# A change to a kernel

A Trainium2 kernel in raw Bass. Each change is traced through the code before it is run; then its result is given, and at the end why.

## The inputs

From the reference program:

~~~python
D_MODEL = 2048
BATCH = 1
SEQ = 256
DEPTH = 1
A_HEADS = 16
A_HEAD_DIM = 128
IDX_HEADS = 16
IDX_DIM = 64
INDEX_TOPK_MAX = 256
B_HEADS = 16
Q_LORA = 512
KV_LORA = 512
QK_NOPE = 128
QK_ROPE = 64
V_HEAD = 128
ROPE_THETA = 10000.0
D_FF = 5632
CONV_W = 3
PLE_DIM = 256
N_BRANCH = 2
Q_BLOCK = 128
DEEPNORM_ALPHA = (2.0 * DEPTH) ** 0.25
DEEPNORM_BETA = (8.0 * DEPTH) ** -0.25
LN_EPS = 1e-5
RMS_EPS = 1e-6
NEG = -1e30
SPLITS = (
    A_HEADS * A_HEAD_DIM,
    A_HEAD_DIM,
    A_HEAD_DIM,
    IDX_HEADS * IDX_DIM,
    IDX_DIM,
    IDX_HEADS,
    Q_LORA,
    KV_LORA,
    QK_ROPE,
    N_BRANCH * D_MODEL,
)
D_IN = sum(SPLITS)
kernel_name = "hybrid_dsa_mla_convffn_deepnorm_block"
_drawn_inputs = setup_inputs
def setup_inputs(seed: int = 0) -> dict:
    key = jax.random.key(seed)
    ks = jax.random.split(key, 24)
    f32 = jnp.float32
    nrm = lambda k, shape, fan_in, gain=1.0: jax.random.normal(k, shape, f32) * (gain * fan_in ** -0.5)
    L = DEPTH
    return {
        'x': jax.random.normal(ks[0], (BATCH, SEQ, D_MODEL), f32),
        'p': jax.random.normal(ks[1], (DEPTH, BATCH, SEQ, PLE_DIM), f32),
        'w_in': nrm(ks[2], (L, D_MODEL, D_IN), D_MODEL),
        'q_a_norm': 1.0 + 0.02 * jax.random.normal(ks[3], (L, Q_LORA), f32),
        'kv_a_norm': 1.0 + 0.02 * jax.random.normal(ks[4], (L, KV_LORA), f32),
        'w_uq': nrm(ks[5], (L, Q_LORA, B_HEADS, QK_NOPE + QK_ROPE), Q_LORA),
        'w_uk': nrm(ks[6], (L, KV_LORA, B_HEADS, QK_NOPE), KV_LORA),
        'w_uv': nrm(ks[7], (L, KV_LORA, B_HEADS, V_HEAD), KV_LORA),
        'w_branch_a': nrm(ks[8], (L, A_HEADS * A_HEAD_DIM, D_MODEL), A_HEADS * A_HEAD_DIM),
        'w_branch_b': nrm(ks[9], (L, B_HEADS * V_HEAD, D_MODEL), B_HEADS * V_HEAD),
        'w_o': nrm(ks[10], (L, D_MODEL, D_MODEL), D_MODEL, DEEPNORM_BETA),
        'ln1_g': 1.0 + 0.02 * jax.random.normal(ks[11], (L, D_MODEL), f32),
        'ln1_b': 0.02 * jax.random.normal(ks[12], (L, D_MODEL), f32),
        'w_up': nrm(ks[13], (L, D_MODEL, 2 * D_FF), D_MODEL),
        'conv_w': nrm(ks[14], (L, CONV_W, 2 * D_FF), CONV_W),
        'conv_b': 0.02 * jax.random.normal(ks[15], (L, 2 * D_FF), f32),
        'w_down': nrm(ks[16], (L, D_FF, D_MODEL), D_FF, DEEPNORM_BETA),
        'w_pg': nrm(ks[17], (L, D_MODEL, D_MODEL), D_MODEL),
        'b_pg': 0.02 * jax.random.normal(ks[18], (L, D_MODEL), f32),
        'w_pe': nrm(ks[19], (L, PLE_DIM, D_MODEL), PLE_DIM),
        'ln2_g': 1.0 + 0.02 * jax.random.normal(ks[20], (L, D_MODEL), f32),
        'ln2_b': 0.02 * jax.random.normal(ks[21], (L, D_MODEL), f32),
    }
def setup_inputs(seed=0):
    import zlib
    import numpy as np
    out = dict(_drawn_inputs(seed))
    spreads = {}
    factors = {'q_a_norm': 8.0,
     'kv_a_norm': 8.0,
     'ln1_g': 3.007,
     'ln1_b': 2.985,
     'conv_b': 7.559,
     'b_pg': 64.0,
     'ln2_g': 8.28,
     'ln2_b': 7.958}
    for name, (base, spread) in spreads.items():
        noise = np.random.default_rng([zlib.crc32(name.encode()), seed]).standard_normal(out[name].shape)
        drawn = base * np.exp(spread * noise) if base else spread * noise
        out[name] = __import__('jax').numpy.asarray(drawn.astype(out[name].dtype))
    for name, factor in factors.items():
        out[name] = (out[name] * factor).astype(out[name].dtype)
    return out
~~~

## The kernel

This version passes the check below. Parts that the changes do not touch are left out, as marked.

~~~python
from contextlib import ExitStack
import numpy as np
import concourse.bass as bass
from concourse import mybir
F32 = mybir.dt.float32
F32R = mybir.dt.float32r
ALU = mybir.AluOpType
ACT = mybir.ActivationFunctionType
AX_X = mybir.AxisListType.X
P = 128
S = 256
D = 2048
HEADS = 16
HD = 128
ROPE = 64
LORA = 512
TOPK = 64
FF = 5632
PLE = 256
ALPHA = 2.0 ** 0.25
LN_EPS = 1e-5
RMS_EPS = 1e-6
NEG = -1e30
SCALE_A = HD ** -0.5
SCALE_B = (HD + ROPE) ** -0.5
RING = 4
TURNS = (2, 3)
AHEAD = 3
BLK = 8
UNIT = BLK * P
DT = D // P
FT = FF // P
LT = LORA // P
N_FEAT = 20
T_KIDX, T_WIDX, T_KA, T_VA, T_QIDX, T_CQ, T_CKV = 0, 1, 2, 3, 4, 12, 16
SC = P + S
BLOCKS = ((0, 0, P), (1, P, S))
U_FEAT, U_QA, U_UQ, U_UK, U_UV = 2 * N_FEAT, 2 * DT, 12, 8, 8
U_GATE, U_BRANCH, U_O, U_PLE, U_PG, U_UP = 4 * DT, 4 * DT, 2 * DT, 4, 2 * DT, 4 * FT
U_DOWN_TILE = -(-FT // BLK)
DOWN_LAST = FT - (U_DOWN_TILE - 1) * BLK
U_BEFORE_DOWN = U_FEAT + U_QA + U_UQ + U_UK + U_UV + U_GATE + U_BRANCH + U_O + U_PLE + U_PG + U_UP
U_ALL = U_BEFORE_DOWN + U_DOWN_TILE * DT
C_CONV = 0
C_SLOPE = C_CONV + 8 * FT
C_LN1G = C_SLOPE + HEADS
C_LN1B = C_LN1G + DT
C_LN2G = C_LN1B + DT
C_LN2B = C_LN2G + DT
C_BPG = C_LN2B + DT
C_QN = C_BPG + DT
C_KVN = C_QN + LT
C_EPS = C_KVN + LT
N_PAR = C_EPS + 3
K_IDENT, K_MEAN = 0, P
K_STAY = 2 * P
K_COS, K_SIN, K_ROT, K_DUP, K_DUPROT = 0, S, 2 * S, 2 * S + P, 2 * S + 2 * P
K_EARLY = 2 * S + 3 * P
FIRST_LOADS = (("x", 0), ("w", 0), ("x", 1), ("x", 2), ("w", 1), ("x", 3), ("w", 2), ("w", AHEAD))
GRAN = 2
NG = DT // GRAN
LN_DVE, LN_POOL = range(0, 4), range(4, NG)
class Count:
    def __init__(self, start=0):
        self.base, self.k = start, 0
    @property
    def value(self):
        return self.base + self.k
    def add(self, n=1):
        self.k += n
def repeat(eng, times, body, *counts):
    starts = [c.value for c, _ in counts]
    with eng.Fori(0, times) as i:
        for (c, n), s in zip(counts, starts):
            c.base, c.k = i * n + s, 0
        body(i)
        assert all(c.k == n for c, n in counts), [(c.k, n) for c, n in counts]
    for (c, n), s in zip(counts, starts):
        c.base, c.k = s + times * n, 0
def hybrid_block(nc, stream, x_t, p_t, params, consts_stay, consts_early, masks, out):
    with ExitStack() as ctx:
        def sb(name, shape, dt=F32):
            return ctx.enter_context(nc.sbuf_tensor(name, shape, dt))
        def overlay(*items):
            with ExitStack() as phase:
                return [phase.enter_context(nc.sbuf_tensor(n, s, d)) for n, s, d in items]
        def gap(name, kib):
            return (name, [P, kib * 256], F32)
# ... lines 89 to 124 left out
        res, _, ple = overlay(("res", [P, DT, S], F32), gap("g5", 95), ("ple", [P, DT, S], F32))
# ... lines 126 to 130 left out
        bank = [ctx.enter_context(nc.psum_tensor(f"bank{i}", [P, 2 * S], F32)) for i in range(8)]
        def sem(name):
            return ctx.enter_context(nc.semaphore(name))
# ... lines 134 to 157 left out
        res_tile, sq_done, ln_mm, ln_msq, ln_mean, ln_var, ln_std, ln_rstd = (sem(n) for n in (
            "res_tile", "sq_done", "ln_mm", "ln_msq", "ln_mean", "ln_var", "ln_std", "ln_rstd"))
        ln_scaled, ln_pool, out_dve, out_act = (sem(n) for n in ("ln_scaled", "ln_pool", "out_dve", "out_act"))
        x1_hi, x1_lo, x1_kept = (sem(n) for n in ("x1_hi", "x1_lo", "x1_kept"))
        ple_read = sem("ple_read")
# ... lines 163 to 165 left out
        dve_step = sem("dve_step")
        out_done = sem("out_done")
        def chunk(g):
            return res[:, GRAN * g:GRAN * g + GRAN]
        def over_tiles(v):
            return v[:].rearrange("p (o s) -> p o s", o=1).to_broadcast([P, GRAN, S])
        def ple_bank(s, k):
            return bank[2 + (2 * s + k) % 6]
        block = ctx.enter_context(nc.Block())
        @block.sync
        def _(sp):
# ... lines 177 to 181 left out
            def load_four(i):
                for s in range(RING):
                    sp.wait_ge(lo_done, i * RING + (s - RING + 1))
                    sp.dma_start(raw[:, s], stream[i * RING + s]).then_inc(loaded[s], 16)
# ... lines 186 to 201 left out
            for n in range(NG):
                g = n // 2 + n % 2 * len(LN_DVE)
                if g in LN_DVE:
                    sp.wait_ge(out_dve, GRAN * (g + 1))
                else:
# ... lines 207 to 211 left out
        def _(pe):
            U, T = Count(), Count()
            pe.sem_inc(mm_done, 1)
            pe.sem_inc(idx_mm, 1)
            pe.sem_inc(sc_b, 1)
            pe.sem_inc(pv_mm, 1)
            def block_mm(s, c, b, x, first, last):
                w = slice(c * P, c * P + P)
                pe.matmul(bank[b][:], w_hi[:, s, w], x, start=first, stop=False)
                return pe.matmul(bank[b][:, S:2 * S], w_lo[:, s, w], x[:, 0:S], start=False, stop=last)
            def take_unit():
                pe.wait_ge(lo_done, U.value + 1)
            def take_bank(users=2, ahead=0):
                pe.wait_ge(bank_free, T.value + (3 - users + ahead))
            def unit_of_tile(s, b, x, k0, n=BLK, first=False, last=False, need=None, ahead=0):
                take_unit()
                if first:
                    take_bank(ahead=ahead)
                for c in range(n):
                    if need:
                        need(k0 + c)
                    ins = block_mm(s, c, b, x[:, k0 + c], first and c == 0, last and c == n - 1)
                ins.then_inc(mm_done, 1)
                U.add()
                if last:
                    T.add()
            def two_tiles(xs, before=None, needs=(None, None)):
                def body(i):
                    for s in range(4):
                        if before and s % 2 == 0:
                            before(i)
                        unit_of_tile(s, s // 2, xs[s // 2], BLK * (s % 2), first=s % 2 == 0,
                                     last=s % 2 == 1, need=needs[s // 2])
                return body
            def by_turns(xs, needs):
                def body(i):
                    for s in range(4):
                        unit_of_tile(s, s % 2, xs[s % 2], BLK * (s // 2), first=s < 2, last=s >= 2,
                                     need=needs[s % 2], ahead=s % 2)
                return body
            def each(sem_, n):
                def need(k):
                    if k % n == 0:
                        pe.wait_ge(sem_, k // n + 1)
                return need
            def outputs(n):
                def need(k):
                    if k % 2 == 0 and n == 1 and k >= BLK:
                        pe.wait_ge(o_lo_pool, (k - BLK) // 2 + 1)
                    elif k % 2 == 0:
                        pe.wait_ge(o_lo, k // 2 + 1 + 4 * (k // BLK) + 4 * n)
                return need
            STD = ((U, 4), (T, 2))
            x2 = (x_hl, x_hl)
            def tiles_split(sem_, start=0):
                def need(k):
                    if DT - 4 <= k < DT:
                        pe.wait_ge(sem_, k + 1 + start)
                    elif k % 4 == 0:
                        pe.wait_ge(sem_, k + 4 + start)
                return need
            def tiles_of_unit(x, k0, nk, per, after=None):
                def body(i):
                    for s in range(4):
# ... lines 276 to 286 left out
                return body
            two_tiles(x2, needs=(each(x_lo, 4), None))(0)
            repeat(pe, N_FEAT // 2 - 1, two_tiles(x2), *STD)
            pe.wait_ge(kc_in, 16)
# ... lines 291 to 299 left out
            J = Count()
            def indexer(i):
                pe.wait_ge(qi_staged, J.value + 1)
                pe.wait_ge(relu_done, 2 * J.value + 2)
                for q, c0, nk in BLOCKS:
                    for b in range(2):
                        h = slice(ROPE * b, ROPE * b + ROPE)
                        key = feat[h, T_KIDX if b == 0 else T_WIDX]
                        ins = pe.matmul(bank[4 + b][:, c0:c0 + nk], qi_st[h, q * P:q * P + P],
                                        key[:, 0:nk], start=True, stop=True)
                ins.then_inc(idx_mm, 1)
                J.add()
# ... lines 312 to 323 left out
            J = Count()
            def rotate(i, s):
                pe.wait_ge(rot_done, J.value + 1)
                pe.matmul(bank[4 + s % 2][:, 0:S], ke[:, K_ROT:K_ROT + P],
                          qp[:, i * 4 + s], start=True, stop=True).then_inc(rot_mm, 1)
                J.add()
# ... lines 330 to 386 left out
            def norm_sums(w):
                for n in range(2):
                    pe.wait_ge(bank_free, T.value + 1 + n)
                    pe.wait_ge(row_added[n], (DT - 1) * (w + 1) + 2)
                    pe.matmul(bank[n][:, 0:S], mean_of, rows[:, n], start=True, stop=False)
                for n, (done, last) in enumerate(((res_tile, res[:, DT - 1]), (sq_done, sq[:, 1]))):
                    pe.wait_ge(done, DT * (w + 1))
                    pe.matmul(bank[n][:, 0:S], mean_of, last, start=False, stop=True).then_inc(ln_mm, 1)
            def embedding_unit(s):
                take_unit()
                for t in range(4):
                    o = ple_bank(s, t // 2)[:, t % 2 * S:t % 2 * S + S]
                    for k in range(2):
                        w = slice((t * 2 + k) * P, (t * 2 + k + 1) * P)
                        pe.matmul(o, w_hi[:, s, w], p_hl[:, k, 0:S], start=k == 0, stop=False)
                        pe.matmul(o, w_hi[:, s, w], p_hl[:, k, S:2 * S], start=False, stop=False)
                        ins = pe.matmul(o, w_lo[:, s, w], p_hl[:, k, 0:S], start=False, stop=k == 1)
                ins.then_inc(mm_done, 1)
                U.add()
            repeat(pe, DT // 2, by_turns((m_hl, m_hl), needs=(tiles_split(m_lo), None)), *STD)
            pe.wait_ge(p_lo, 1)
            embedding_unit(0)
# ... lines 409 to 412 left out
            embedding_unit(3)
            repeat(pe, DT // 2, by_turns((x1_hl, x1_hl), needs=(each(x1_lo, GRAN), None)), *STD)
            repeat(pe, FT, two_tiles((x1_hl, x1_hl)), *STD)
            def down(i):
                for s in range(2 * U_DOWN_TILE):
                    t, c = divmod(s, U_DOWN_TILE)
                    lastu = c == U_DOWN_TILE - 1
                    unit_of_tile(s % RING, t, act_hl, c * BLK, DOWN_LAST if lastu else BLK,
                                 first=c == 0, last=lastu, need=tiles_split(act_lo, 1) if t == 0 else None)
            repeat(pe, DT // 2, down, (U, 2 * U_DOWN_TILE), (T, 2))
            norm_sums(1)
        @block.scalar
        def _(act):
            U, T = Count(), Count()
            act.sem_inc(relu_done, 2)
            act.sem_inc(gate_th, 2)
            def split_hi(s, n=UNIT):
                v, turn = (s + AHEAD) % RING, (s + AHEAD) // RING
                act.wait_ge(loaded[v], (U.value - s) * (16 // RING) + 16 * (turn + 1))
                act.wait_ge(mm_done, U.value + 1)
                act.activation(w_hi[:, v, 0:n], raw[:, v, 0:n], ACT.Copy).then_inc(hi_done, 1)
            def read_half(b, scale=1.0):
                act.wait_ge(mm_done, U.value + 1)
                act.wait_ge(bank_free, T.value + 1)
                act.activation(half[:, b % 2], bank[b][:, 0:S], ACT.Copy, scale=scale).then_inc(half_done, 1)
                T.add()
            def two_tiles(scale=1.0, before=None, after=None, ends=(1, 3)):
                def body(i):
                    for s in range(4):
                        split_hi(s)
                        U.add()
                        if s % 2 and before:
                            before(i)
                        if s in ends:
                            read_half(ends.index(s), scale)
                            if after:
                                after(i, ends.index(s))
                return body
            def tiles_of_unit(per, after=None):
                def body(i):
                    for s in range(4):
                        split_hi(s)
                        U.add()
                        for t in range(per):
                            read_half((2 + s * per + t) % 4)
                        if after:
                            after(s)
                return body
            STD = ((U, 4), (T, 2))
# ... lines 462 to 473 left out
            J = Count()
            def indexer(i):
                act.wait_ge(idx_mm, J.value + 2)
                for b in range(2):
                    act.wait_ge(idx_used, 2 * J.value + 1 + b)
                    act.activation(rel[:, b], bank[4 + b][:, 0:SC], ACT.Relu).then_inc(relu_done, 1)
                J.add()
            repeat(act, 4, two_tiles(before=indexer), *STD, (J, 2))
            act.wait_ge(par_in, 16)
            for n in range(2):
                act.wait_ge(rms_mm, n + 1)
                k = SCALE_B ** 2 if n == 0 else 1.0
                e = C_EPS + (2 if n == 0 else 1)
                act.activation(c_std[:, n], bank[6 + n][:, 0:S], ACT.Sqrt, scale=D / (LORA * k),
                               bias=par[:, e:e + 1]).then_inc(rms_std, 1)
            for n, t in enumerate((T_CQ, T_CKV)):
# ... lines 490 to 493 left out
            R = Count()
            def read_rotation(s):
                act.wait_ge(rot_mm, R.value + 1)
                act.wait_ge(rot_done, R.value + 1)
                act.activation(tmp[:, s % 2], bank[4 + s % 2][:, 0:S], ACT.Copy).then_inc(rot_read, 1)
                R.add()
            repeat(act, U_UQ // 4, tiles_of_unit(2), (U, 4), (T, 8))
            repeat(act, U_UK // 4, tiles_of_unit(2, after=read_rotation), (U, 4), (T, 8), (R, 4))
            def values(i):
                for s in range(4):
                    split_hi(s)
                    U.add()
                    act.wait_ge(mm_done, U.value + 1)
                    act.activation(v_mla[:, :, bass.ds(i * (4 * S) + s * S, S)],
                                   bank[s % 2][:].rearrange("p (b n) -> p b n", b=2), ACT.Copy
                                   ).then_inc(bank_free, 1)
                    T.add()
# ... lines 511 to 513 left out
            def heads(i):
                for par_ in range(2):
# ... lines 516 to 529 left out
                    act.wait_ge(bank_free, T.value + 2)
                    act.activation(gate[:, i * 4 + 2 * par_], tmp[:, 0], ACT.Tanh, scale=0.5).then_inc(gate_th, 1)
                    split_hi(3)
                    U.add()
# ... lines 534 to 537 left out
                    act.wait_ge(bank_free, T.value + 2)
                    act.activation(gate[:, i * 4 + 2 * par_ + 1], tmp[:, 1], ACT.Tanh, scale=0.5
                                   ).then_inc(gate_th, 1)
                    Hd.add()
# ... lines 542 to 554 left out
            N, A = Count(), Count()
            def squares(i, b):
                act.wait_ge(res_tile, N.value + 1)
                act.wait_ge(row_added[1], A.value + 1)
                A.add()
                act.activation(sq[:, b], res[:, i * 2 + b], ACT.Square).then_inc(sq_done, 1)
                N.add()
            def bring_sqrt_table():
                act.activation(eps_std[:], par[:, C_EPS:C_EPS + 1], ACT.Sqrt)
            def norm(w):
                act.wait_ge(ln_mean, w + 1)
                act.activation(var[:], mean[:], ACT.Square).then_inc(ln_msq, 1)
                act.wait_ge(ln_var, w + 1)
                act.activation(rstd[:], rstd[:], ACT.Sqrt, bias=par[:, C_EPS:C_EPS + 1]).then_inc(ln_std, 1)
# ... lines 569 to 572 left out
            def next_unit(s):
                split_hi(s)
                U.add()
            def keep_embedding(s):
                act.wait_ge(mm_done, first_ple + s + 2)
                for k in range(2):
                    act.activation(ple[:, 4 * s + 2 * k:4 * s + 2 * k + 2],
                                   ple_bank(s, k)[:].rearrange("p (t s) -> p t s", t=2), ACT.Copy
                                   ).then_inc(ple_read, 1)
            def x1_high(g):
                if g in LN_DVE:
                    act.wait_ge(ln_scaled, g + 1)
                    for t in range(GRAN * g, GRAN * g + GRAN):
                        act.activation(x1_hl[:, t, 0:S], res[:, t], ACT.Identity,
                                       bias=par[:, C_LN1B + t:C_LN1B + t + 1]).then_inc(x1_hi, 1)
                else:
                    act.wait_ge(ln_pool, g - LN_POOL[0] + 1)
                    t = slice(GRAN * g, GRAN * g + GRAN)
                    act.activation(x1_hl[:, t, 0:S], res[:, t], ACT.Copy).then_inc(x1_hi, GRAN)
# ... lines 592 to 607 left out
            G = Count()
            def pg_sigmoid(i, b):
                if b == 0:
                    return
                for b in range(2):
                    act.wait_ge(bank_free, T.value + 1 + b)
                    act.activation(tmp[:, b], tmp[:, b], ACT.Tanh, scale=0.5,
                                   bias=par[:, bass.ds(i * 2 + (C_BPG + b), 1)]).then_inc(pg_th, 1)
                for b in range(2):
                    act.wait_ge(pg_th, G.value + 1)
                    act.activation(tmp[:, b], tmp[:, b], ACT.Copy, scale=0.5, bias=0.5).then_inc(pg_sig, 1)
                    G.add()
            repeat(act, DT // 2, two_tiles(after=pg_sigmoid, ends=TURNS), *STD, (G, 2))
            J = Count()
            def silu_tanh(i, b):
                if b == 1:
                    act.wait_ge(cv_done, 2 * J.value + 1)
                    act.wait_ge(cv_free, J.value + 1)
                    act.activation(th[:], cv[:, 0], ACT.Tanh, scale=0.5).then_inc(th_done, 1)
                    act.wait_ge(th_done, J.value + 1)
                    act.activation(sig[:], th[:], ACT.Copy, bias=0.5, scale=0.5).then_inc(sig_done, 1)
                    J.add()
            repeat(act, FT, two_tiles(after=silu_tanh), *STD, (J, 1))
            def down(final):
                def body(i):
                    n_s = 2 * U_DOWN_TILE
                    for s in range(n_s):
                        if not (final and s + AHEAD >= n_s):
                            split_hi_down(s)
                        U.add()
                        if s % U_DOWN_TILE == U_DOWN_TILE - 1:
                            read_half(s // U_DOWN_TILE)
                            squares(i, s // U_DOWN_TILE)
                return body
            def split_hi_down(s):
                n = DOWN_LAST if (s + AHEAD) % U_DOWN_TILE == U_DOWN_TILE - 1 else BLK
                v, turn = (s + AHEAD) % RING, (s + AHEAD) // RING
                act.wait_ge(loaded[v], (U.value - s) * (16 // RING) + 16 * (turn + 1))
                act.wait_ge(mm_done, U.value + 1)
                act.activation(w_hi[:, v, 0:n * P], raw[:, v, 0:n * P], ACT.Copy).then_inc(hi_done, 1)
# ... lines 648 to 651 left out
            for g in LN_POOL:
                act.wait_ge(ln_pool, len(LN_POOL) + g - LN_POOL[0] + 1)
                for t in range(GRAN * g, GRAN * g + GRAN):
                    act.activation(res[:, t], res[:, t], ACT.Identity, scale=par[:, C_LN2G + t:C_LN2G + t + 1],
                                   bias=par[:, C_LN2B + t:C_LN2B + t + 1]).then_inc(out_act, 1)
        @block.vector
        def _(dve):
            U, T, H, V = Count(), Count(), Count(), Count()
            dve.sem_inc(bank_free, 2)
            dve.sem_inc(idx_used, 2)
            dve.sem_inc(rot_done, 2)
            dve.sem_inc(o_out, 2)
            def step(ins):
                ins.then_inc(dve_step, 1)
                V.add()
            def steps_done():
                dve.wait_ge(dve_step, V.value)
            def sub(o, a, b):
                return dve.tensor_tensor(o, a, b, ALU.subtract)
            def stt(o, a, s, b, op0, op1):
                return dve.scalar_tensor_tensor(out=o, in0=a, scalar=s, in1=b, op0=op0, op1=op1)
            def f32(ap):
                return ap.bitcast(F32)
            def split_lo(s, n=UNIT):
                v = (s + AHEAD) % RING
                dve.wait_ge(hi_done, U.value + (AHEAD + 1))
                sub(w_lo[:, v, 0:n], raw[:, v, 0:n], f32(w_hi[:, v, 0:n])).then_inc(lo_done, 1)
            def add_half(b, o, scale=1.0):
                dve.wait_ge(half_done, H.value + 1)
                stt(o, bank[b][:, S:2 * S], scale, half[:, b % 2], ALU.mult, ALU.add).then_inc(bank_free, 1)
                H.add()
                T.add()
            def tile_done():
                dve.wait_ge(bank_free, T.value + 2)
            def two_tiles(take, ends=(1, 3)):
                def body(i):
                    for s in range(4):
                        split_lo(s)
                        U.add()
                        if s in ends:
                            take(i, ends.index(s))
                return body
            STD = ((U, 4), (T, 2), (H, 2))
# ... lines 695 to 711 left out
            dve.wait_ge(bank_free, 2 + 4)
            step(dve.tensor_scalar(ka_s[:], feat[:, T_KA], SCALE_A, None, ALU.mult))
            steps_done()
            dve.sem_inc(pre_read, 1)
            step(dve.tensor_tensor(kpe[:], kpe[:], tmp[:, 0], ALU.add))
            steps_done()
            dve.sem_inc(pre_read, 1)
            J = Count()
            def q_and_indexer(i, b):
                add_half(b, qa[:, i * 2 + b])
                for e in range(2):
                    dve.wait_ge(relu_done, 2 * J.value + 3 + e)
                    dve.wait_ge(idx_used, 2 * J.value + 2 + e)
                    for q, c0, nk in BLOCKS:
                        ins = stt(score[:, c0:c0 + nk], rel[:, e, c0:c0 + nk],
                                  wix[:, q, bass.ds(i * 4 + (2 * b + e), 1)],
                                  score[:, c0:c0 + nk], ALU.mult, ALU.add)
                    ins.then_inc(idx_used, 1)
                J.add()
            repeat(dve, 4, two_tiles(q_and_indexer), *STD, (J, 2))
            dve.wait_ge(par_in, 16)
            def latent_norm(n):
                t = (T_CQ, T_CKV)[n]
                dve.wait_ge(rms_std, n + 1)
                step(dve.reciprocal(c_std[:, n], c_std[:, n]))
                steps_done()
                for k in range(LT):
                    g = (C_QN, C_KVN)[n] + k
                    stt(feat[:, t + k], feat[:, t + k], par[:, g:g + 1], c_std[:, n], ALU.mult, ALU.mult
                        ).then_inc(rms_n, 1)
            def latent_split(n):
                t, k = (T_CQ, T_CKV)[n], slice(LT * n, LT * n + LT)
                dve.wait_ge(rms_hi, n + 1)
                sub(c_hl[:, k, S:2 * S], feat[:, t:t + LT], f32(c_hl[:, k, 0:S])).then_inc(rms_lo, 1)
            latent_norm(0)
            step(dve.tensor_scalar(par[:, C_BPG:C_BPG + DT], par[:, C_BPG:C_BPG + DT], 0.5, None, ALU.mult))
            dve.wait_ge(caus_in, 16)
            dve.wait_ge(idx_used, 2 + HEADS)
            step(dve.tensor_tensor(score[:], score[:], caus[:], ALU.add))
            steps_done()
            step(dve.tensor_copy(work[:], score[:]))
            def topk_round():
                for q, c0, nk in BLOCKS:
                    steps_done()
                    dve.memset(spare[:], 0.0)
                    step(dve.max(top8[:, q], work[:, c0:c0 + nk]))
                    steps_done()
                    dve.memset(spare[:], 0.0)
                    step(dve.match_replace(out=work[:, c0:c0 + nk], in_to_replace=top8[:, q],
                                           in_values=work[:, c0:c0 + nk], imm_value=-3e38))
            def q_and_topk(first):
                def take(i, b):
                    add_half(b, qa[:, i * 2 + (DT // 2 + 2 * first + b)])
                    topk_round()
                return take
            two_tiles(q_and_topk(0))(0)
            latent_norm(1)
            two_tiles(q_and_topk(1))(0)
            latent_split(0)
            two_tiles(q_and_topk(2))(0)
            latent_split(1)
            two_tiles(q_and_topk(3))(0)
            gt, eq = rel[:, 0], rel[:, 1]
            def select(part):
                steps_done()
                if part == 0:
                    for q, c0, nk in BLOCKS:
                        c = slice(c0, c0 + nk)
                        step(dve.tensor_scalar(gt[:, c], score[:, c], top8[:, q, 7:8], None, ALU.is_gt))
                        step(dve.tensor_scalar(eq[:, c], score[:, c], top8[:, q, 7:8], None, ALU.is_equal))
                elif part == 1:
                    for q, c0, nk in BLOCKS:
                        c = slice(c0, c0 + nk)
                        step(dve.tensor_reduce(cnt[:, q:q + 1], gt[:, c], AX_X, ALU.add))
                        step(dve.tensor_tensor_scan(work[:, c], eq[:, c], eq[:, c], 0.0, ALU.add, ALU.max))
                elif part == 2:
                    step(dve.tensor_scalar(cnt[:], cnt[:], -1.0, float(TOPK), ALU.mult, ALU.add))
                    steps_done()
                    for q, c0, nk in BLOCKS:
                        c = slice(c0, c0 + nk)
                        step(stt(work[:, c], work[:, c], cnt[:, q:q + 1], eq[:, c], ALU.is_le, ALU.mult))
                else:
                    step(dve.tensor_tensor(work[:], work[:], gt, ALU.add))
                    steps_done()
                    step(dve.tensor_scalar(work[:], work[:], -1.0, -NEG, ALU.add, ALU.mult))
                    steps_done()
                    step(dve.tensor_tensor(madd[:], work[:], caus[:], ALU.add))
            R = Count()
            def rope_sum(j, b):
                dve.wait_ge(rot_mul, 2 * R.value + 2)
                dve.tensor_tensor(qp[:, j], qp[:, j], tmp[:, b], ALU.add).then_inc(rot_done, 1)
                R.add()
            def latent_tiles(base, rope, between=None):
                def body(i):
                    for s in range(4):
                        split_lo(s)
                        U.add()
                        if rope and s:
                            rope_sum(i * 4 + (s - 1), (s - 1) % 2)
                        for t in range(2):
                            add_half((2 * s + t + 2) % 4, qk[:, i * 8 + (base + 2 * s + t)])
                        if between:
                            between(s)
                    if rope:
                        rope_sum(i * 4 + 3, 1)
                return body
            latent_tiles(0, False, select)(0)
            steps_done()
            repeat(dve, U_UQ // 4 - 1, latent_tiles(8, False), (U, 4), (T, 8), (H, 8))
            repeat(dve, U_UK // 4, latent_tiles(24, True), (U, 4), (T, 8), (H, 8), (R, 4))
            def values(i):
                for s in range(4):
                    split_lo(s)
                    U.add()
                    T.add()
            repeat(dve, U_UV // 4, values, (U, 4), (T, 4))
            Hd = Count()
            dve.wait_ge(dist_in, 16)
            def gate_tile(b):
                dve.wait_ge(gate_th, G.value + 1)
                add_half(b, tmp[:, b])
                G.add()
            G = Count()
            def heads(i):
                for par_ in range(2):
                    h = Hd.value
                    split_lo(0)
                    U.add()
                    step(stt(bias[:], dist[:], par[:, bass.ds(i * 2 + (C_SLOPE + par_), 1)], madd[:],
                             ALU.mult, ALU.add))
                    steps_done()
                    dve.wait_ge(sc_a, h + 1)
                    step(dve.tensor_tensor(prob[:, 0], bank[2][:, 0:SC], bias[:], ALU.add))
                    dve.wait_ge(sc_b, h + 2)
                    step(dve.tensor_tensor(prob[:, 1], bank[3][:, 0:SC], caus[:], ALU.add))
                    steps_done()
                    for q, c0, nk in BLOCKS:
                        dve.tensor_reduce(nmx[:, :, q], prob[:, :, c0:c0 + nk], AX_X, ALU.max, negate=True
                                          ).then_inc(nmx_ready, 1)
                    split_lo(1)
                    U.add()
                    dve.wait_ge(exp_done, 4 * h + 4)
                    step(dve.reciprocal(rsm[:], sm[:]))
                    steps_done()
                    for m in range(2):
                        for q, c0, nk in BLOCKS:
                            c = 2 * m + q
                            dve.tensor_scalar(prob[:, m, c0:c0 + nk], prob[:, m, c0:c0 + nk],
                                              rsm[:, c:c + 1], None, ALU.mult).then_inc(prob_ready, 1)
                    gate_tile(0)
                    split_lo(2)
                    U.add()
                    dve.wait_ge(tr_mm, h + 1)
                    dve.wait_ge(pv_mm, h + 1)
                    dve.tensor_copy(prob_t[:, 1], bank[5][:, 0:SC]).then_inc(pt_b, 1)
                    split_lo(3)
                    U.add()
                    gate_tile(1)
                    dve.wait_ge(pv_mm, h + 2)
                    step(dve.tensor_scalar(qa[:, i * 2 + par_], bank[6 + par_][:, 0:S], 1.0, None, ALU.mult))
                    steps_done()
                    dve.tensor_scalar(qn[:, i * 2 + par_], bank[6 + par_][:, S:2 * S], 1.0, None, ALU.mult
                                      ).then_inc(o_out, 1)
                    Hd.add()
            repeat(dve, HEADS // 2, heads, (U, 8), (T, 4), (H, 4), (Hd, 2), (G, 4), (V, 10))
            n = 0
            dve.wait_ge(o_out, HEADS + 2)
            for src, dst, k0 in branch_inputs[0:3]:
                for k in range(k0, k0 + BLK, 2):
                    n += 1
                    dve.wait_ge(o_hi, n)
                    sub(dst[:, k:k + 2, S:2 * S], src[:, k:k + 2], f32(dst[:, k:k + 2, 0:S])).then_inc(o_lo, 1)
            dve.wait_ge(gate_th, 2 + 2 * DT)
            def split_tile(hl, j, v, done):
                step(dve.tensor_scalar(hl[:, j, 0:S], v, 1.0, None, ALU.mult))
                steps_done()
                sub(hl[:, j, S:2 * S], v, f32(hl[:, j, 0:S])).then_inc(done, 1)
            def gated(i, b):
                add_half(b, tmp[:, b], 0.5)
                tile_done()
                step(stt(tmp[:, b], gate[:, i * 2 + b], 1.0, tmp[:, b], ALU.add, ALU.mult))
                if b:
                    steps_done()
                    step(dve.tensor_tensor(merged[:], tmp[:, 0], tmp[:, 1], ALU.add))
                    steps_done()
                    split_tile(m_hl, i, merged[:], m_lo)
            repeat(dve, DT, two_tiles(gated, TURNS), *STD, (V, 4))
            dve.wait_ge(m_lo, DT)
            def norm(w):
                dve.wait_ge(ln_mm, 2 * w + 1)
                dve.tensor_copy(mean[:], bank[0][:, 0:S]).then_inc(ln_mean, 1)
                dve.wait_ge(ln_msq, w + 1)
                dve.wait_ge(ln_mm, 2 * w + 2)
                step(dve.tensor_tensor(var[:], bank[1][:, 0:S], var[:], ALU.subtract))
                steps_done()
                dve.tensor_scalar(rstd[:], var[:], 0.0, None, ALU.max).then_inc(ln_var, 1)
                dve.wait_ge(ln_mean, w + 1)
                centre(0)
                dve.wait_ge(ln_std, w + 1)
                step(dve.reciprocal(rstd[:], rstd[:]))
                steps_done()
                dve.sem_inc(ln_rstd, 1)
                for g in LN_DVE[1:]:
                    centre(g)
            def centre(g):
                step(sub(chunk(g), chunk(g), over_tiles(mean)))
            def scale(g, c_g):
                for t in range(GRAN * g, GRAN * g + GRAN):
                    step(stt(res[:, t], res[:, t], par[:, c_g + t:c_g + t + 1], rstd[:], ALU.mult, ALU.mult))
                steps_done()
            def x1_split(g):
                dve.wait_ge(x1_hi, GRAN * (g + 1))
                if g in LN_DVE:
                    for t in range(GRAN * g, GRAN * g + GRAN):
                        ins = stt(x1_hl[:, t, S:2 * S], res[:, t], par[:, C_LN1B + t:C_LN1B + t + 1],
                                  f32(x1_hl[:, t, 0:S]), ALU.add, ALU.subtract)
                else:
                    t = slice(GRAN * g, GRAN * g + GRAN)
                    ins = sub(x1_hl[:, t, S:2 * S], res[:, t], f32(x1_hl[:, t, 0:S]))
                ins.then_inc(x1_lo, 1)
            def next_unit(s):
                split_lo(s)
                U.add()
            def residual(i, b):
                add_half(b, tmp[:, b])
                tile_done()
                dve.wait_ge(res_in, 16)
                stt(res[:, i * 2 + b], res[:, i * 2 + b], ALPHA, tmp[:, b], ALU.mult, ALU.add).then_inc(res_tile, 1)
            repeat(dve, DT // 2, two_tiles(residual, TURNS), *STD)
            first_ple = U.value
            norm(0)
            for g in range(NG):
                if g in LN_DVE:
                    scale(g, C_LN1G)
                    dve.sem_inc(ln_scaled, 1)
                if g in (0, 1, 3, 4):
                    next_unit(U.value - first_ple)
                if g:
                    x1_split(g - 1)
            x1_split(NG - 1)
            dve.wait_ge(ple_read, 8)
            dve.wait_ge(x1_kept, 1)
            G = Count()
            def embed(i, b):
                add_half(b, tmp[:, b])
                if b == 0:
                    return
                for b in range(2):
                    t = i * 2 + b
                    dve.wait_ge(pg_sig, G.value + 1)
                    G.add()
                    step(dve.tensor_tensor(tmp[:, b], tmp[:, b], ple[:, t], ALU.mult))
                for b in range(2):
                    t = i * 2 + b
                    steps_done()
                    step(stt(res[:, t], res[:, t], ALPHA, tmp[:, b], ALU.mult, ALU.add))
            repeat(dve, DT // 2, two_tiles(embed, TURNS), *STD, (G, 2), (V, 4))
            steps_done()
            J = Count()
            step(dve.memset(u[:, :, 0:2], 0.0))
            steps_done()
            def conv(i, b):
                w = [par[:, bass.ds(i * 8 + (C_CONV + 4 * b + k), 1)] for k in range(4)]
                add_half(b, u[:, b, 2:S + 2])
                tile_done()
                dve.wait_ge(cv_free, J.value + 1)
                step(dve.tensor_scalar(cv[:, b], u[:, b, 2:S + 2], w[2], w[3], ALU.mult, ALU.add))
                steps_done()
                step(stt(cv[:, b], u[:, b, 1:S + 1], w[1], cv[:, b], ALU.mult, ALU.add))
                steps_done()
                stt(cv[:, b], u[:, b, 0:S], w[0], cv[:, b], ALU.mult, ALU.add).then_inc(cv_done, 1)
                if b == 1:
                    J.add()
            repeat(dve, FT, two_tiles(conv), *STD, (J, 1), (V, 4))
            def down(final):
                def body(i):
                    n_s = 2 * U_DOWN_TILE
                    for s in range(n_s):
                        if not (final and s + AHEAD >= n_s):
                            last = (s + AHEAD) % U_DOWN_TILE == U_DOWN_TILE - 1
                            split_lo(s, (DOWN_LAST if last else BLK) * P)
                        U.add()
                        if s % U_DOWN_TILE == U_DOWN_TILE - 1:
                            b = s // U_DOWN_TILE
                            t = i * 2 + b
                            add_half(b, tmp[:, b])
                            tile_done()
                            dve.tensor_tensor(res[:, t], res[:, t], tmp[:, b], ALU.add).then_inc(res_tile, 1)
                return body
            repeat(dve, DT // 2 - 1, down(False), (U, 2 * U_DOWN_TILE), (T, 2), (H, 2))
            down(True)(DT // 2 - 1)
            norm(1)
            for g in LN_DVE:
                scale(g, C_LN2G)
                for t in range(GRAN * g, GRAN * g + GRAN):
                    dve.tensor_scalar(res[:, t], res[:, t], par[:, C_LN2B + t:C_LN2B + t + 1], None, ALU.add
                                      ).then_inc(out_dve, 1)
        @block.gpsimd
        def _(pool):
            pool.sem_inc(row_added[0], 2)
            pool.sem_inc(row_added[1], 2)
            pool.wait_ge(bank_free, 2 + 12)
            with pool.Fori(0, HEADS // 2) as j:
                pool.wait_ge(idx_mm, j + 1)
                pool.tensor_copy(qi_st[:], feat[:, j + T_QIDX]).then_inc(qi_staged, 1)
            V, R = Count(), Count()
            pool.wait_ge(ke_in, 16)
            def step(ins):
                ins.then_inc(pool_step, 1)
                V.add()
            def steps_done():
                pool.wait_ge(pool_step, V.value)
            def rope(i):
                for s in range(4):
                    j = i * 4 + s
                    pool.wait_ge(rot_read, R.value + 1)
                    pool.tensor_tensor(tmp[:, s % 2], tmp[:, s % 2], ke[:, K_SIN:K_SIN + S], ALU.mult
                                       ).then_inc(rot_mul, 1)
                    pool.tensor_tensor(qp[:, j], qp[:, j], ke[:, K_COS:K_COS + S], ALU.mult
                                       ).then_inc(rot_mul, 1)
                    R.add()
            repeat(pool, U_UK // 4, rope, (R, 4))
            pool.wait_ge(rot_done, 2 + 8)
            pool.wait_ge(bank_free, 2 + N_FEAT + DT + 40)
            with pool.Fori(0, HEADS // 2) as i:
                for par_ in range(2):
                    pool.wait_ge(sc_b, i * 2 + (par_ + 1))
                    if par_ == 0:
                        pool.tensor_copy(qp_st[:], qp[:, i])
                    pool.tensor_copy(qa_st[:], qa[:, i * 2 + par_])
                    pool.tensor_copy(qn_st[:], qn[:, i * 2 + par_]).then_inc(q_staged, 1)
                    pool.wait_ge(pv_mm, i * 2 + (par_ + 1))
                    pool.wait_ge(bank_free, 2 + N_FEAT + DT + 40 + U_UV)
                    pool.tensor_copy(v_st[:], v_mla[:, :, bass.ds(i * (2 * HD) + par_ * HD, HD)]
                                     ).then_inc(v_staged, 1)
            for n, k in enumerate(range(BLK, DT, 2)):
                pool.wait_ge(o_hi, 3 * (BLK // 2) + n + 1)
                pool.tensor_tensor(ob_hl[:, k:k + 2, S:2 * S], qn[:, k:k + 2], ob_hl[:, k:k + 2, 0:S].bitcast(F32),
                                   ALU.subtract).then_inc(o_lo_pool, 1)
            pool.wait_ge(p_hi, 1)
            pool.tensor_tensor(p_hl[:, :, S:2 * S], p_raw[:], p_hl[:, :, 0:S].bitcast(F32), ALU.subtract
                               ).then_inc(p_lo, 1)
            A = Count()
            def add_row(w, t, b):
                for n, (done, new) in enumerate(((res_tile, res[:, t]), (sq_done, sq[:, b]))):
                    pool.wait_ge(row_added[n], A.value + 2)
                    pool.wait_ge(done, A.value + 1 + w)
                    pool.tensor_tensor(rows[:, n], rows[:, n], new, ALU.add).then_inc(row_added[n], 1)
                A.add()
            def add_rows(w):
                def body(i):
                    for b in range(2):
                        add_row(w, i * 2 + b, b)
                repeat(pool, DT // 2 - 1, body, (A, 2))
                add_row(w, DT - 2, 0)
            def clear_rows():
                step(pool.memset(rows[:], 0.0))
                steps_done()
            def norm(w):
                pool.wait_ge(sq_done, DT * (w + 1))
                pool.wait_ge(ln_mean, w + 1)
                for c in LN_POOL:
                    step(pool.tensor_tensor(chunk(c), chunk(c), over_tiles(mean), ALU.subtract))
                steps_done()
                pool.wait_ge(ln_rstd, w + 1)
                for g in LN_POOL:
                    ins = pool.tensor_tensor(chunk(g), chunk(g), over_tiles(rstd), ALU.mult)
                    if w == 0:
                        step(ins)
                        steps_done()
                        for t in range(GRAN * g, GRAN * g + GRAN):
                            ins = pool.tensor_scalar(res[:, t], res[:, t], par[:, C_LN1G + t:C_LN1G + t + 1],
                                                     par[:, C_LN1B + t:C_LN1B + t + 1], ALU.mult, ALU.add)
                    ins.then_inc(ln_pool, 1)
            pool.wait_ge(m_lo, DT)
            clear_rows()
            add_rows(0)
            norm(0)
            for g in LN_DVE:
                pool.wait_ge(x1_lo, g + 1)
                for t in range(GRAN * g, GRAN * g + GRAN):
                    step(pool.tensor_scalar(res[:, t], res[:, t], 1.0, par[:, C_LN1B + t:C_LN1B + t + 1],
                                            ALU.mult, ALU.add))
            steps_done()
            pool.sem_inc(x1_kept, 1)
            J = Count()
            pool.sem_inc(cv_free, 1)
            pool.sem_inc(act_lo, 1)
            def activate(j):
                pool.wait_ge(act_lo, J.value + 1)
                pool.wait_ge(sig_done, J.value + 1)
                step(pool.tensor_tensor(av[:], sig[:], cv[:, 0], ALU.mult))
                pool.wait_ge(cv_done, 2 * J.value + 2)
                steps_done()
                step(pool.tensor_tensor(av[:], av[:], cv[:, 1], ALU.mult))
                steps_done()
                pool.sem_inc(cv_free, 1)
                step(pool.tensor_copy(act_hl[:, j, 0:S], av[:]))
                steps_done()
                pool.tensor_tensor(act_hl[:, j, S:2 * S], av[:], act_hl[:, j, 0:S].bitcast(F32), ALU.subtract
                                   ).then_inc(act_lo, 1)
                J.add()
            repeat(pool, FT, activate, (J, 1), (V, 3))
            clear_rows()
            add_rows(1)
            norm(1)
def feature_tiles(w_in):
    at = np.cumsum([0, HEADS * HD, HD, HD, HEADS * ROPE, ROPE, HEADS, LORA, LORA, ROPE, 2 * D])
    q_a, k_a, v_a, q_idx, k_idx, w_idx, c_q, c_kv, k_pe, gates = (
        w_in[:, a:b] for a, b in zip(at[:-1], at[1:]))
    pad = np.zeros((D, ROPE - HEADS), w_in.dtype)
    first = np.concatenate([k_idx, k_pe, w_idx, pad, k_idx, k_a, v_a, q_idx, c_q, c_kv], axis=1)
    return first, q_a, gates
def units_two_per_tile(w):
    n = w.shape[1] // P
    return w.reshape(2, BLK, P, n, P).transpose(3, 0, 2, 1, 4).reshape(2 * n, P, UNIT)
def units_by_turns(w):
    u = units_two_per_tile(w)
    return u.reshape(-1, 2, 2, P, UNIT).transpose(0, 2, 1, 3, 4).reshape(u.shape)
def units_of_tiles(w, per):
    k, n = w.shape[0] // P, w.shape[1] // P
    return w.reshape(k, P, n // per, per, P).transpose(2, 1, 3, 0, 4).reshape(n // per, P, UNIT)
def in_pairs(a, b):
    k = a.shape[0]
    return np.stack([a.reshape(k, -1, P), b.reshape(k, -1, P)], axis=2).reshape(k, -1)
def by_tile(v):
    return v.reshape(-1, P).T
def feature_major(a):
    return np.ascontiguousarray(a.T.reshape(-1, P, S).transpose(1, 0, 2))
def constants():
    t = np.arange(S)
    diff = t[:, None] - t[None, :]
    sc = np.concatenate([diff[0:P, 0:P], diff[P:S, 0:S]], axis=1)
    masks = np.stack([np.where(sc >= 0, 0.0, NEG), sc]).astype(np.float32)
    inv = np.float32(10000.0) ** (-np.arange(0, ROPE, 2, dtype=np.float32) / np.float32(ROPE))
    ang = inv[:, None] * t.astype(np.float32)[None, :]
    cos, sin = (np.tile(f(ang).astype(np.float32), (4, 1)) for f in (np.cos, np.sin))
    rot = np.zeros((P, P), np.float32)
# ... lines 1150 to 1163 left out
def kernel(**inputs):
# ... lines 1165 to 1182 left out
    assert stream.shape[0] == U_ALL
    conv = np.concatenate([w["conv_w"], w["conv_b"][None]])
    conv = conv.reshape(4, 2, FT, P).transpose(3, 2, 1, 0).reshape(P, -1)
    slopes = np.tile(-np.exp2(-8.0 * np.arange(1, HEADS + 1) / HEADS).astype(np.float32), (P, 1))
    eps = np.tile(np.array([LN_EPS, RMS_EPS, RMS_EPS / SCALE_B ** 2], np.float32), (P, 1))
# ... lines 1188 to 1196 left out
    args = [nc.dram_tensor(k, v.shape, F32, kind="ExternalInput").ap() for k, v in arrays.items()]
    args.append(nc.dram_tensor("out", (P, DT, S), F32, kind="ExternalOutput").ap())
# ... lines 1199 to 1203 left out
~~~

## The check

Each version is built for the chip and then run in the instruction-level simulator with its race detector on. The run must end, and the outputs must be finite and agree with the reference within bounds. A version can fail by a data race, a semaphore race, a deadlock, NaN or inf, wrong values, a read of memory that it has not written, or a refusal by the build. The simulator fills memory that was never written with NaN and refuses most reads of bytes that still belong to an earlier tile. The race detector takes semaphore waits and drains, with what follows from them, as order. Queue order serves between TensorE's matmuls and transposes, except in the row-tile case below; on another engine it does not order a compute instruction's write after an earlier compute instruction's read, whatever the distance. It also counts as data races, when nothing orders them, two engines on one PSUM bank and 32-partition quadrant, reads included; two matmuls from different row tiles of one tiling mode into one bank and quadrant; and two Pool instructions in which different Q7 cores both read or both write the same 16 partitions, the cores being counted from each operand's start partition. A wait on an engine's compute instruction covers its earlier compute instructions. Most reads of SBUF or PSUM bytes last written under another tensor's name are refused, padding included.

## Change 1, to the kernel above

~~~diff
--- before.py
+++ after.py
@@ -911,14 +911,17 @@
                 step(dve.reciprocal(rstd[:], rstd[:]))
                 steps_done()
                 dve.sem_inc(ln_rstd, 1)
-                for g in LN_DVE[1:]:
-                    centre(g)
             def centre(g):
                 step(sub(chunk(g), chunk(g), over_tiles(mean)))
-            def scale(g, c_g):
+            def scale(g, c_g, done=None):
+                steps_done()
                 for t in range(GRAN * g, GRAN * g + GRAN):
                     step(stt(res[:, t], res[:, t], par[:, c_g + t:c_g + t + 1], rstd[:], ALU.mult, ALU.mult))
                 steps_done()
+                if done:
+                    dve.sem_inc(done, 1)
+                if g + 1 in LN_DVE:
+                    centre(g + 1)
             def x1_split(g):
                 dve.wait_ge(x1_hi, GRAN * (g + 1))
                 if g in LN_DVE:
@@ -942,9 +945,8 @@
             norm(0)
             for g in range(NG):
                 if g in LN_DVE:
-                    scale(g, C_LN1G)
-                    dve.sem_inc(ln_scaled, 1)
-                if g in (0, 1, 3, 4):
+                    scale(g, C_LN1G, ln_scaled)
+                if g in (0, 1, 3, 5):
                     next_unit(U.value - first_ple)
                 if g:
                     x1_split(g - 1)
~~~

### Trace

1. The diff, hunk by hunk.
   - `norm` on DVE loses the loop `for g in LN_DVE[1:]: centre(g)`. It touches `res` chunks 1 to 3, reads `mean`, and counts on `dve_step`.
   - `scale` gains a leading `steps_done()`, an optional `dve.sem_inc(done, 1)`, and `centre(g + 1)` when `g + 1 in LN_DVE`.
   - The first caller passes `ln_scaled` and drops its own increment.
   - The fourth `next_unit` moves from g = 4 to g = 5. It touches `w_lo`, `raw`, `w_hi`, `hi_done` and `lo_done`.

2. Is every chunk still centred exactly once? `LN_DVE = range(0, 4)`. `norm` keeps `centre(0)`. `scale(0)` issues `centre(1)`, `scale(1)` issues `centre(2)`, `scale(2)` issues `centre(3)`, and `scale(3)` tests 4, which is outside the range. Chunks 4 to 7 belong to Pool through `for c in LN_POOL`. The second caller, `scale(g, C_LN2G)`, has `done=None`, yet the centring line is outside `if done:`, so the final norm centres chunks 1 to 3 too.

3. Is each centring finished before its chunk is scaled? For g = 0, `centre(0)` precedes the reciprocal's `steps_done()` in `norm`. For g = 1, `centre(1)` is the last step of `scale(0)`, and `x1_split(0)` has not yet been issued (at g = 0, `if g:` is false), only `next_unit`. `scale(1)` opens with `steps_done()`, which waits for the full `V.value`, `centre(1)` included. For g = 3 the same opening line covers `centre(3)`. This wait is necessary, because the Trainium skill's VectorE page says that the DRAIN does not make a read after write on the same engine safe. The added line supplies it.

4. Do the step counts still agree? Per norm, the centres give 1 + 3 steps and `scale` gives 2 per chunk, as before. These are unrolled outside `repeat`, and the later `repeat(..., (V, 4))` starts from the current value. No assertion covers the moved steps, and every `steps_done()` waits for precisely what has been issued.

5. Is `ln_scaled` raised only after the scaled data lands? In `scale` the order is the two `stt` steps, `steps_done()`, then `dve.sem_inc(done, 1)`, then the next centre. The sequencer holds the increment behind the wait on instruction completions. ACT's `act.wait_ge(ln_scaled, g + 1)` gets 1, 2, 3, 4 in turn, all from DVE. There is one increment per chunk, so no doubled or missing one. The object is a semaphore handle already used as an argument, and nothing printed makes it false in `if done:`.

6. Can the later centre collide with another engine on `res`? After `ln_scaled` = 1, ACT reads tiles 0 and 1 in `x1_high(0)` while DVE's `centre(1)` writes tiles 2 and 3. After `ln_scaled` = 3, ACT may read tiles 4 and 5 while `centre(3)` writes tiles 6 and 7. These are disjoint. Pool touches the low chunks only after `pool.wait_ge(x1_lo, g + 1)`, and `x1_split(g)` comes after `scale(g + 1)`, or after `scale(3)` for g = 3, at which point chunk g is long centred.

   Earlier readers are ACT's squares and Pool's row sums. DVE waits `ln_mm` 2w + 2; PE's second sum waits `sq_done` at DT(w + 1) and `row_added` at (DT-1)(w+1)+2. Those reads are therefore complete. PE's own direct read is tile 15, not a DVE chunk.

7. Does `mean` survive longer? It is now read until `centre(3)`, while `x1_high(0)` may already be writing `x1_hl`. Its allocation is in omitted lines. Printed writes to `mean` occur only in DVE's `norm`, and the next is norm 1. The `centre(3)` read is covered by `steps_done()` in `scale(3)` before that write. As to shared storage with `x1_hl` or `ple`: Pool already reads `mean` for chunks 4 to 7 with no order against DVE's release of `x1_high(0)`, so the passing version could not have had that overlap under the race detector. ACT's Square of `mean` finished under `ln_msq`.

8. The final norm, by hand. `scale(0, C_LN2G)` scales tiles 0 and 1, waits, and issues `centre(1)` on tiles 2 and 3. Then `dve.tensor_scalar` adds the bias to tiles 0 and 1 with `out_dve` 1 and 2. Its read of the scaled tiles, and its write after the `stt` reads, are behind the second `steps_done()`. At g = 3 there is no centre, and `out_dve` ends at 8, the value `sp.wait_ge(out_dve, GRAN * (g + 1))` asks for. Each new adjacent pair is on different tiles.

9. Does moving `next_unit` change which slot it splits? The argument is `U.value - first_ple`, so the four calls still carry 0, 1, 2, 3 and slots 3, 0, 1, 2. Call 3 waits `hi_done` at first_ple + 7 and splits unit first_ple + 6. `U` still ends at first_ple + 4.

10. Can the move close a cycle? New order on DVE: g = 4 runs `x1_split(3)`, then g = 5 runs call 3 followed by `x1_split(4)`. `x1_split(3)` waits `x1_hi` = 8 from ACT, so the question is whether ACT, before that, needs the `lo_done` of unit first_ple + 6.
    - `x1_high(0..3)` needs `ln_scaled` up to 4, raised by g = 3.
    - `x1_high(4..7)` needs `ln_pool`, which rests on `ln_mean` and `ln_rstd`, both given in `norm`.
    - ACT's order at lines 592 to 607 is left out, but the units are bounded. Its fourth `split_hi` waits `mm_done` first_ple + 4, meaning embedding units 0 to 2 are done. `keep_embedding(3)` waits first_ple + 5, all four embedding units.
    - Embedding unit 3 needs `lo_done` first_ple + 4, given by call 0 at g = 0.
    - The load of unit first_ple + 6 reuses the slot of first_ple + 2, whose split preceded the norm.

    None of these needs call 3.

11. Who does need call 3? PE's third gate unit takes `lo_done` first_ple + 7. PE reaches it after two units that need `x1_lo` up to 4, which `x1_split(3)` now gives slightly earlier. The load of first_ple + 10 also follows it. ACT's later splits wait on those, but the `x1_hi` needed by DVE comes before ACT's gate loop. Pool's `x1_kept` needs `x1_lo` = 4 only.

12. Does `w_lo` reuse stay safe? Call 3 overwrites the slot of unit first_ple + 2. Its `hi_done` wait implies that ACT saw `mm_done` first_ple + 4, so PE had finished that unit. Later placement cannot weaken it.

13. Weighing. No fault was found. The riskiest new access is `centre(g + 1)` followed by the in-place `stt` on the same chunk, closed by the leading `steps_done()` of `scale`. The slid `next_unit` could only deadlock through a dependency of ACT on unit first_ple + 6, and the printed waits stop short of it. The residual doubt is the omitted ACT order and allocations. The forecast is that the version passes.

Verdict before the run: it passes the check (chance of passing: 91 in 100).

### Result

The version passed the check.

## Why change 1 passed

A near version failed with a data race:

~~~text
RaceCondition: Single-core race (core 0)
READ(res) without proper synchronization with prior op WRITE(res) which is DVE instruction #889, but this READ is only synchronized with DVE instructions through #888.
Prior Instruction I-4424 : DVE TensorTensor out=[dt.float32@res_set+512:[[4096, 128], [1, 512]]] in=[dt.float32@res_set+512:[[4096, 128], [1, 512]], dt.float32@mean_set:[[256, 128], [0, 2], [1, 256]]] op=AluOpType.subtract  update:S[dve_step]++1
[cut]
~~~

From that version to this one:

~~~diff
--- before.py
+++ after.py
@@ -915,4 +915,5 @@
                 step(sub(chunk(g), chunk(g), over_tiles(mean)))
             def scale(g, c_g, done=None):
+                steps_done()
                 for t in range(GRAN * g, GRAN * g + GRAN):
                     step(stt(res[:, t], res[:, t], par[:, c_g + t:c_g + t + 1], rstd[:], ALU.mult, ALU.mult))
@@ -946,5 +947,5 @@
                 if g in LN_DVE:
                     scale(g, C_LN1G, ln_scaled)
-                if g in (1, 2, 4, 5):
+                if g in (0, 1, 3, 5):
                     next_unit(U.value - first_ple)
                 if g:
~~~

The change moves `centre(g + 1)` after the trailing `steps_done()` of `scale(g)`, so that wait no longer covers it. The next DVE use of the chunk is the in-place `stt` in `scale(g + 1)`. The added `steps_done()` at the head of `scale` waits for the full `V.value`, including that centring. In the kernel before the change, every centre was issued in `norm`. The reciprocal's `steps_done()` covered chunk 0, and the trailing wait of `scale(0)` covered chunks 1 to 3.

The near version lacks the head wait. It also places its `next_unit` calls at g = 1, 2, 4 and 5, but `next_unit` waits only on `hi_done` from ACT, so that difference does not order `centre(1)`. The message names DVE #889, a subtract of `mean` at offset 512, 512 elements long: tiles 2 and 3, so `centre(1)`. The reader is not printed, but is likely the first `stt` of `scale(1)`. It was synchronized only through #888, as the wait before `centre(1)` would leave it.

The check's rule is that waits and drains order DVE accesses. The Trainium skill's VectorE page likewise says that the DRAIN does not make a same-engine read after write safe. The near version was not run on a chip.

`ln_scaled` still rises only after the scaled tiles land, and each later centre touches other tiles.

The trace in hindsight. The forecast was right. Step 3 decided it: `scale(1)` opens with a wait that includes `centre(1)`, the very pair in the near version's message. Steps 7 and 10 leaned on left-out lines: the allocation of `mean`, and ACT's order around `keep_embedding` and `x1_high`. The pass settles for the simulator that the longer life of `mean` and the moved `next_unit` cause no race or deadlock here.

To carry over. When a DVE step is moved past the wait that used to cover it, check that another completion wait stands between it and the next DVE instruction reading its output; queue order does not make that read safe.
